# A change to a kernel

A Trainium2 kernel in raw Bass. Each change is traced through the code before it is run; then its result is given, and at the end why.

## The inputs

From the reference program:

~~~python
D_MODEL = 1024
BATCH = 1
SEQ = 512
DEPTH = 2
CHUNK = 64
Q_BLOCK = 128
HEAD_DIM = 64
N_HEADS_DIFF = 4
DIFF_V_DIM = 2 * HEAD_DIM
N_HEADS_SB = 8
N_HEADS_FOX = 8
W_DIFF = N_HEADS_DIFF * DIFF_V_DIM
W_SB = N_HEADS_SB * HEAD_DIM
W_FOX = N_HEADS_FOX * HEAD_DIM
D_MIX = W_DIFF + W_SB + W_FOX
ROT_DIM = HEAD_DIM // 4
ROPE_THETA = 500000.0
NORM_EPS = 1e-6
IN_SPLITS = [W_DIFF, W_DIFF, W_DIFF, W_DIFF,
             W_SB, W_SB, W_SB, W_SB,
             W_FOX, W_FOX, W_FOX, W_FOX,
             N_HEADS_FOX]
D_IN = sum(IN_SPLITS)
GRID_W = 64
CTX_LEN = 256
N_MIXERS = 4
EPS = 1e-6
NEG_INF = -1e30
F32 = jnp.float32
HY_ORDER = 2
HY_SHORT = 3
HY_EMB = 33
HY_FFN = 64
HY_FAST_DECAY = 0.3
HY_SLOW_DECAY = 1.5
HY_TARGET = 1e-2
HY_SHIFT = 0.05
SW_HQ = 16
SW_HKV = 4
SW_REP = SW_HQ // SW_HKV
SW_HD = 64
SW_WINDOW = 128
SW_BLOCK = SW_WINDOW
ROPE_BASE = 10000.0
GD_H = 8
GD_DK = 128
GD_DV = 128
GD_QK = GD_H * GD_DK
GD_V = GD_H * GD_DV
GD_CONV = 3
GD_CHUNK = 64
def setup_inputs(seed=0):
    out = dict(first_inputs(seed))
    for name, value in second_inputs(seed + 1).items():
        if name != "x":
            out[name + "_2"] = value
    return out
def setup_inputs(seed=0):
    import zlib
    import numpy as np
    out = dict(_drawn_inputs(seed))
    spreads = {}
    factors = {'diff_subln': 3.566,
     'ctx_2': 4.753,
     'ada_b_2': 3.944,
     'norm1_w_2': 8.0,
     'norm2_w_2': 39.707,
     'final_norm_w_2': 8.675,
     'hy_b_in_2': 7.938,
     'hy_short_b_2': 7.566,
     'hy_ffn_b1_2': 5.915,
     'hy_ffn_b2_2': 4.331,
     'hy_sin_freq_2': 8.0,
     'hy_b_out_2': 64.0,
     'sw_sink_2': 8.0}
    for name, (base, spread) in spreads.items():
        noise = np.random.default_rng([zlib.crc32(name.encode()), seed]).standard_normal(out[name].shape)
        drawn = base * np.exp(spread * noise) if base else spread * noise
        out[name] = jnp.asarray(drawn.astype(out[name].dtype))
    for name, factor in factors.items():
        out[name] = (out[name] * factor).astype(out[name].dtype)
    return out
~~~

## The kernel

This version passes the check below. Parts that the changes do not touch are left out, as marked.

~~~python
from contextlib import ExitStack
import math
import numpy as np
import concourse.bass as bass
from concourse import mybir
F32 = mybir.dt.float32
BF16 = mybir.dt.bfloat16
ALU = mybir.AluOpType
ACT = mybir.ActivationFunctionType
AX_X = mybir.AxisListType.X
P = 128
D = 1024
KD = D // P
T = 512
TC = 256
# ... lines 16 to 28 left out
    at = 0
# ... lines 30 to 53 left out
    two = lambda a: np.concatenate([a, a], axis=0)
    blk = lambda a: np.block([[a, np.zeros_like(a)], [np.zeros_like(a), a]]).astype(np.float32)
    c["rope"] = np.concatenate([two(rc), two(rs), blk(perm)], axis=1)
    row = np.repeat(np.arange(T // 64, dtype=np.float32), 64)
# ... lines 58 to 79 left out
        tt = np.linspace(0.0, 1.0, L, dtype=np.float32)[:, None]
# ... lines 81 to 96 left out
class Map:
    def __init__(self, at=0):
        self.at = at
    def take(self, n):
        a = self.at
        self.at += n
        return a
# ... lines 104 to 107 left out
        self.last = None
        self.phase = 0
        self.loop = None
    def mark(self, sem=None):
        sem = sem or f"{self.name}_step"
        self.counts[sem] = self.counts.get(sem, 0) + 1
        self.last = (self.sems[sem], self.counts[sem])
        return self.sems[sem]
# ... lines 116 to 118 left out
        self.last = None
# ... lines 120 to 131 left out
    first, last = A.sems["_range"]
# ... lines 133 to 135 left out
    return sum(1 for x in who[:t + 1] if x == who[t])
# ... lines 137 to 144 left out
def build(nc, a, out):
    with ExitStack() as ctx:
        S = {}
# ... lines 148 to 162 left out
        ID_, ON_, GV_, LV_, LS_, MOD_ = (total.take(P), total.take(P), total.take(N_GV), total.take(N_LV),
                                         total.take(DEPTH * N_LV), total.take(2 * 96))
        MISC_ = total.take(96)
        SC_ = total.take(KD * 32)
        IDB_ = total.take(64)
# ... lines 168 to 170 left out
        ps = ctx.enter_context(nc.psum_tensor("ps", [P, 8, 512], F32))
        def v(at, *dims, p=P, p0=0):
            n = int(np.prod(dims))
            x = M[p0:p0 + p, at:at + n]
            if len(dims) == 2:
                x = x.rearrange("p (a b) -> p a b", b=dims[1])
            if len(dims) == 3:
                x = x.rearrange("p (a b c) -> p a b c", b=dims[1], c=dims[2])
            return x
# ... lines 180 to 185 left out
        IDENT, ONES = v(ID_, P), v(ON_, P)
        MISC = v(MISC_, 96)
# ... lines 188 to 190 left out
        IDB = half_words(IDB_, P)
# ... lines 192 to 200 left out
        block = ctx.enter_context(nc.Block())
        eps_col = MISC[:, 0:1]
        one_col = MISC[:, 1:2]
        mm = nc.tensor.matmul
        tr = nc.tensor.transpose
        act = nc.scalar.activation
        tt, ts, stt = nc.vector.tensor_tensor, nc.vector.tensor_scalar, nc.vector.scalar_tensor_tensor
# ... lines 208 to 268 left out
        def act_norm(A, src, sq, rs, n, bank, turn):
# ... lines 270 to 272 left out
            act(rs, ps[:, bank, 0:n], ACT.Sqrt, bias=eps_col, scale=1.0 / D).then_inc(A.mark("rstd"), 1)
# ... lines 274 to 310 left out
        SMALL = MISC[:, 32:96]
# ... lines 312 to 316 left out
        def pe_hyb_proj(A, st):
            A.e.wait_ge(S["rstd"], 1)
            for j in range(len(HK)):
# ... lines 320 to 347 left out
                if j % 4 == 3:
# ... lines 349 to 351 left out
                    if c == 8:
                        A.e.wait_ge(S["m_ready"], 1)
# ... lines 354 to 367 left out
        def dve_mod_cols(A, l, c):
            A.e.wait_ge(S["k_ready"], c + 1)
            nc.vector.transpose(MTURN, ps[:, 4 + c % 2, :]).then_inc(A.mark("m_ready"), 1)
            A.e.wait_ge(*A.last)
            dst = v(MOD_, DEPTH, 96)[:, bass.ds(l, 1), 32 * c:32 * c + 32].rearrange("p o (a b) -> p (o a) b", b=2)
            tt(dst, MTURN.rearrange("p (a b) -> p a b", b=32)[:, :, 0:2],
               lv("ada_b", 16 * c, 16).unsqueeze(2).to_broadcast([P, 16, 2]), ALU.add).then_inc(A.mark(), 1)
        SQ = v(QT_, KD, 512)
        RS = v(TMP_, 512)
        def act_hyb_proj(A, l):
            e = A.e
            act(RS, ps[:, 7, :], ACT.Sqrt, bias=eps_col, scale=1.0 / D).then_inc(A.mark("rstd"), 1)
# ... lines 380 to 384 left out
            for j in range(len(HK)):
# ... lines 386 to 390 left out
                if j == 35:
                    A.e.wait_ge(S["d_ready"], 1)
                    act(SMALL[:, 2:4], ps[:, 7, 0:2], ACT.Exp).then_inc(A.mark("a_ready"), 1)
                if j == 11:
                    FT = SMALLROW
                    A.e.wait_ge(S["b_ready"], 1)
                    act(FT[1], FT[1], ACT.Exp, scale=-1.0).then_inc(A.mark(), 1)
                    A.e.wait_ge(*A.last)
                    act(FT[1], FT[1], ACT.Ln, bias=MISC[0:8, 1:2]).then_inc(A.mark("c_ready"), 1)
            A.e.wait_ge(S["const_in"], 48)
            end_phase(A)
        def dve_forget_arguments(A):
            FT = SMALLROW
            A.e.wait_ge(S["f_ready"], 1)
            ts(FT[0], ps[0:8, 7, :], lv("f_bias", p=8), None, ALU.add).then_inc(A.mark(), 1)
# ... lines 406 to 411 left out
        def dve_forget_sums(A):
# ... lines 413 to 416 left out
            tt(HOT, IDENT[:, 0:8], IDENT[:, 32:40], ALU.add).then_inc(A.mark(), 1)
            A.e.wait_ge(*A.last)
            tt(HOT, HOT, IDENT[:, 64:72], ALU.add).then_inc(A.mark(), 1)
# ... lines 420 to 476 left out
        def dve_rope(A, r):
# ... lines 478 to 483 left out
            tt(x, x, RT, ALU.add).then_inc(A.mark(), 1)
# ... lines 485 to 495 left out
        def pe_attn(A):
            for s in range(len(UN) + LAG):
                if s < len(UN):
                    kind, pair, i = UN[s]
                    if s >= 2:
                        A.e.wait_ge(S["probs"], s - 1)
# ... lines 502 to 512 left out
                    m.then_inc(A.mark("scores"), 1)
                if s >= LAG:
# ... lines 515 to 517 left out
                    if done > 0:
                        A.e.wait_ge(S["turned_out"], done)
                    A.e.wait_ge(S["weights"], u + 1)
                    lo = 512 - (i + 1) * P if kind == 1 else 0
# ... lines 522 to 525 left out
                    m.then_inc(A.mark("turned"), 1)
# ... lines 527 to 530 left out
        def pe_pv(A, hh):
            kind, pair = HEADS[hh]
            A.e.wait_ge(S["turned_out"], NQ * (hh + 1))
# ... lines 534 to 536 left out
            wide = P if kind == 0 else 64
# ... lines 538 to 542 left out
            m.then_inc(A.mark("o_full"), 1)
        def act_attn(A):
            mxn = 0
            for s in range(len(UN) + LAG):
                if s < len(UN):
# ... lines 548 to 551 left out
                    if s >= 4:
                        A.e.wait_ge(S["turned"], s - 3)
                    if kind == 1:
                        A.e.wait_ge(S["scores"], s + 1)
                        act(pset[:, :, 512 - kw:512], ps[:, b0:b0 + 2, 0:kw], ACT.Sigmoid, scale=-1.0).then_inc(A.mark("probs"), 1)
                    else:
                        mxn += 1
                        A.e.wait_ge(S["maxima"], mxn)
                        for c in range(2):
                            at = 2 * (s % 4) + c
                            act(pset[:, c, 0:kw], ps[:, b0 + c, 0:kw], ACT.Exp, bias=SMALL[:, 16 + at:17 + at],
                                accum_out=SMALL[:, 32 + at:33 + at]).then_inc(A.mark("probs" if c else None), 1)
                if s >= LAG:
# ... lines 565 to 567 left out
                    A.e.wait_ge(S["turned"], u + 1)
                    if i == 0 and hh >= 2:
                        A.e.wait_ge(S["o_full"], hh if hh == 4 else hh - 1)
# ... lines 571 to 573 left out
                    act(dst, src, ACT.Copy).then_inc(A.mark("turned_out"), 1)
            end_phase(A)
        def dve_attn(A):
            def evac_o(hh):
                kind, pair = HEADS[hh]
                A.e.wait_ge(S["o_full"], hh + 1)
                if kind == 0:
                    nc.vector.tensor_copy(QT[:, pair, :], ps[:, 6 + hh % 2, :]).then_inc(A.mark("o_out"), 1)
                else:
                    g = GT[:, 4 * kind + pair, :]
                    tt(g, ps[:, 6 + hh % 2, :], g, ALU.mult).then_inc(A.mark("o_out"), 1)
# ... lines 585 to 587 left out
            for s in range(len(UN) + LAG + 1):
                if s < len(UN):
                    kind, pair, i = UN[s]
                    kw = (i + 1) * P
                    if kind != 1:
                        at = 16 + 2 * (s % 4)
                        A.e.wait_ge(S["scores"], s + 1)
                        nc.vector.tensor_reduce(SMALL[:, at:at + 2], ps[:, 2 * (s % 2):2 * (s % 2) + 2, 0:kw], AX_X, ALU.max,
                                                negate=True).then_inc(A.mark("maxima"), 1)
                if 1 <= s <= len(UN):
# ... lines 598 to 603 left out
                    A.e.wait_ge(S["probs"], u + 1)
# ... lines 605 to 612 left out
                    else:
# ... lines 614 to 616 left out
                        if kind == 0:
# ... lines 618 to 621 left out
                            stt(p0, p0, inv[:, 0:1], p1, ALU.mult, ALU.add).then_inc(A.mark("weights"), 1)
# ... lines 623 to 674 left out
        def act_hyb_out(A):
            for h in range(4):
                act(SQS[:, h, :], QT[:, h, :], ACT.Square).then_inc(A.mark("squares"), 1)
            for h in range(4):
                A.e.wait_ge(S["stat"], h + 1)
                act(RSH[:, h, :], ps[:, h, :], ACT.Sqrt, bias=eps_col, scale=1.0 / P).then_inc(A.mark("rstd"), 1)
# ... lines 681 to 684 left out
            act(RS, ps[:, 0, :], ACT.Sqrt, bias=eps_col, scale=1.0 / D).then_inc(A.mark("rstd"), 1)
# ... lines 686 to 689 left out
        def dve_hyb_out(A):
# ... lines 691 to 699 left out
            for k in range(KD):
                stt(YS[:, k, :], YS[:, k, :], lv("g_post", k), RS, ALU.mult, ALU.mult).then_inc(A.mark(), 1)
                scaled = A.last
                if k:
                    tt(XT[:, k - 1, :], XT[:, k - 1, :], YS[:, k - 1, :], ALU.add).then_inc(A.mark("b_ready"), 1)
                A.e.wait_ge(*scaled)
            tt(XT[:, KD - 1, :], XT[:, KD - 1, :], YS[:, KD - 1, :], ALU.add).then_inc(A.mark("b_ready"), 1)
# ... lines 707 to 709 left out
        def act_mod_norm(A, n, sq, rs, layer, which, turn, bank=7):
            L, X, H = side(n)
            act_norm(A, X, sq, rs, L, bank, turn)
            for k in range(KD):
                A.e.wait_ge(S["scaled"], (turn - 1) * KD + k + 1)
                act(H[:, k, :], H[:, k, :], ACT.Identity, bias=mod(layer, which, k, n)).then_inc(A.mark("h_ready"), 1)
        def dve_mod_norm(A, n, sq, rs, layer, which, norm, turn):
            L, X, H = side(n)
# ... lines 718 to 720 left out
            stt(g, sc, 1.0, gv(norm, layer * KD, KD), ALU.add, ALU.mult).then_inc(A.mark(), 1)
# ... lines 722 to 762 left out
        def load_filter_out(e, sem, n):
            c, o = UNITS[n]
            for d in range(2):
                lo = o * 2048 + d * 1024 + c * 512
                e.dma_start(v(W3_, 512, p=64, p0=64 * d), a["hy_ffn_w3_2"][:, lo:lo + 512]).then_inc(sem, 16)
            e.dma_start(FB, a["hy_filter_bias_2"][o:o + 1, c * 512:(c + 1) * 512]).then_inc(sem, 16)
        def pe_filter(A, y, j, m, bank):
            r = 64 * (m % 2)
            lo = j * P
# ... lines 772 to 775 left out
        def dve_filter(A, y, n, j, done, bank, biased=None):
# ... lines 777 to 780 left out
            if j == 0:
                A.e.wait_ge(*A.last)
                tt(y.HE[0:1, 0, 0, :], y.HE[0:1, 0, 0, :], FB, ALU.add).then_inc(A.mark(biased), 1)
        def dve_filter_fold(A, y, j, half):
# ... lines 785 to 787 left out
            if half == 0:
                tt(x0, ra, rb, ALU.add).then_inc(A.mark(), 1)
                tt(x1, ra, rb, ALU.subtract).then_inc(A.mark(), 1)
                A.e.wait_ge(*A.last)
                tt(ra, rc, rd, ALU.add).then_inc(A.mark(), 1)
                tt(rb, rc, rd, ALU.subtract).then_inc(A.mark(), 1)
            else:
                tt(rc, x0, ra, ALU.add).then_inc(A.mark(), 1)
                tt(rd, x0, ra, ALU.subtract).then_inc(A.mark(), 1)
                A.e.wait_ge(*A.last)
                tt(ra, x1, rb, ALU.add).then_inc(A.mark(), 1)
                tt(rb, x1, rb, ALU.subtract).then_inc(A.mark("filter_folded"), 1)
        def act_hy_a(A, y):
# ... lines 801 to 812 left out
            for j in range(24):
# ... lines 814 to 818 left out
                act(y.UT[j % 2][:, 1:L + 1], ps[:, j % 4, 0:L], ACT.Identity, bias=gv("hy_b_in", j)).then_inc(A.mark("act_out"), 1)
# ... lines 820 to 824 left out
        def pe_hy_a(A, y, st):
# ... lines 826 to 830 left out
            for j in range(24):
# ... lines 832 to 846 left out
                for t in range(y.ne):
                    if j == FILTER_AT[t]:
                        if t == 0:
                            A.e.wait_ge(S["const_in"], 16 * 9)
                            A.e.wait_ge(S["i_ready"], 1)
# ... lines 852 to 865 left out
        def dve_hy_a(A, y):
            L = y.L
            dve_mod_norm(A, y.n, v(KS_, KD, L), v(y.Q_, L), 0, 0, "norm1", 1)
            for r in range(2):
# ... lines 870 to 873 left out
                ts(x, src, gv("ffn_b1" if r == 0 else "ffn_b2", p=rows), gv("freq", r, p=rows), ALU.add, ALU.mult).then_inc(A.mark(), 1)
                A.e.wait_ge(*A.last)
                ts(n, x, 1 / TWO_PI, MAGIC, ALU.mult, ALU.add).then_inc(A.mark(), 1)
                A.e.wait_ge(*A.last)
                ts(n, n, -MAGIC, None, ALU.add).then_inc(A.mark(), 1)
                A.e.wait_ge(*A.last)
                stt(x, n, -PI2_HI, x, ALU.mult, ALU.add).then_inc(A.mark(), 1)
                A.e.wait_ge(*A.last)
                stt(x, n, -PI2_LO, x, ALU.mult, ALU.add).then_inc(A.mark(), 1)
# ... lines 883 to 887 left out
            nc.vector.tensor_copy(y.HR, y.H2[:, ::-1]).then_inc(A.mark("i_ready"), 1)
# ... lines 889 to 892 left out
            for j in range(24):
                u, o = y.UT[j % 2], y.U3[:, j, :]
                A.e.wait_ge(S["act_out"], j + 1)
                ts(o, u[:, 1:L + 1], gv("hy_sw", 24 + j), gv("hy_sb", j), ALU.mult, ALU.add).then_inc(A.mark(), 1)
                A.e.wait_ge(*A.last)
                stt(o, u[:, 0:L], gv("hy_sw", j), o, ALU.mult, ALU.add).then_inc(A.mark(), 1)
                A.e.wait_ge(*A.last)
                stt(o, u[:, 2:L + 2], gv("hy_sw", 48 + j), o, ALU.mult, ALU.add).then_inc(A.mark("dve_out"), 1)
# ... lines 901 to 907 left out
        def pe_hy_b(A, y, st):
            ne = y.ne
            def spectrum(n):
# ... lines 911 to 913 left out
                if n:
                    A.e.wait_ge(S["turned_out"], 2 * ne * n)
# ... lines 916 to 931 left out
            def turn(n):
# ... lines 933 to 937 left out
                for j in range(2 * ne):
                    for b in range(4):
                        m = tr(ps[:, j, b * P:(b + 1) * P], y.FOLD[:, j // ne, b, j % ne * P:(j % ne + 1) * P], IDENT)
                    m.then_inc(A.mark("turned"), 1)
            def data(n):
                c, o = UNITS[n]
                A.e.wait_ge(S["turned_out"], 2 * ne * (n + 1))
# ... lines 945 to 956 left out
            def inverse(n):
                KS = y.KS[n % 2]
                for b in range(4):
# ... lines 960 to 975 left out
                    m.then_inc(A.mark("o_full"), 1)
# ... lines 977 to 988 left out
        def act_hy_b(A, y):
            ne = y.ne
            load_filter_out(A.e, S["filter_in"], 1)
            for n in range(-1, LAST + 1):
                if n < LAST:
                    KS = y.KS[(n + 1) % 2]
                    if n >= 1:
                        A.e.wait_ge(S["o_full"], 4 * n)
# ... lines 997 to 1005 left out
                    for j in range(2 * ne):
                        A.e.wait_ge(S["turned"], 2 * ne * (n + 1) + j + 1)
                        act(y.natural(c)[:, j, :], ps[:, j, :], ACT.Copy).then_inc(A.mark("turned_out"), 1)
                if n >= 0:
                    for b in range(4):
                        A.e.wait_ge(S["o_full"], 4 * n + b + 1)
# ... lines 1012 to 1016 left out
        def dve_hy_b(A, y):
            ne, L, H = y.ne, y.L, y.H
            def products(n):
# ... lines 1020 to 1022 left out
                for i in range(2 * ne):
# ... lines 1024 to 1033 left out
                    if i == 0:
                        tt(ki, q[2], q[3], ALU.add).then_inc(A.mark(), 1)
# ... lines 1036 to 1038 left out
                    else:
                        tt(ki, q[2], q[3], ALU.add).then_inc(A.mark("d_ready"), 1)
                    A.e.wait_ge(*A.last)
            def fold(n):
                c = UNITS[n][0]
                for b in range(4):
                    u = y.U3[:, 4 * c + b, :]
                    tt(y.FOLD[:, 0, b, :], u[:, 0:H], u[:, H:L][:, ::-1], ALU.add).then_inc(A.mark(), 1)
# ... lines 1047 to 1052 left out
            def gate(n, b):
# ... lines 1054 to 1057 left out
                tt(z[:, 0:H], pa[:, 1:H + 1], pb[:, 1:H + 1], ALU.add).then_inc(A.mark(), 1)
# ... lines 1059 to 1061 left out
            for n in range(-1, LAST + 1):
# ... lines 1063 to 1068 left out
                if n < 0:
                    A.e.wait_ge(S["turned"], 2 * ne)
# ... lines 1071 to 1091 left out
        def dve_proj_out(A, n, tmp, layer, bias):
            L, X, _ = side(n)
            for b in range(KD):
                A.e.wait_ge(S["psum_full"], b + 1)
                g = mod(layer, 2, b, n)
                if bias:
                    ts(tmp, ps[:, b, 0:L], gv(bias, b), g, ALU.add, ALU.mult).then_inc(A.mark(), 1)
                    A.e.wait_ge(*A.last)
                    tt(X[:, b, :], X[:, b, :], tmp, ALU.add).then_inc(A.mark(), 1)
                    A.e.wait_ge(*A.last)
                else:
                    stt(X[:, b, :], ps[:, b, 0:L], g, X[:, b, :], ALU.mult, ALU.add).then_inc(A.mark(), 1)
# ... lines 1104 to 1116 left out
        GROUP = 4
# ... lines 1118 to 1182 left out
        def act_moe_a(A, m_):
# ... lines 1184 to 1191 left out
            for z, n in enumerate(m_.sides):
                L, _, t0 = m_.side(n)[0:3]
                A.e.wait_ge(S["psum_full"], z + 1)
                act(LOGITS[:, t0 * P:t0 * P + L], ps[0:16, 4 + z, 0:L], ACT.Copy).then_inc(A.mark("act_out"), 1)
            for z, n in enumerate(m_.sides):
                L, _, t0 = m_.side(n)[0:3]
                A.e.wait_ge(S["maxima"], z + 1)
                for t in range(L // P):
                    act(AFF[:, t0 + t, :], ps[:, 6 - z, (t0 + t) * 16:(t0 + t + 1) * 16], ACT.Exp,
                               bias=MISC[:, 48 + t0 + t:49 + t0 + t], accum_out=MISC[:, 56 + t0 + t:57 + t0 + t]).then_inc(A.mark(), 1)
                act(MISC[:, 4:5], MISC[:, 2:3], ACT.Copy).then_inc(A.mark("probs"), 1)
            A.e.wait_ge(S["const_in"], 32)
            end_phase(A)
        def pe_moe_a(A, m_):
# ... lines 1206 to 1216 left out
            for z, n in enumerate(m_.sides):
# ... lines 1218 to 1223 left out
                m.then_inc(A.mark("scores"), 1)
            end_phase(A)
        def dve_moe_a(A, m_):
# ... lines 1227 to 1231 left out
            for z, n in enumerate(m_.sides):
                L, _, t0 = m_.side(n)[0:3]
                nt = L // P
                A.e.wait_ge(S["scores"], z + 1)
                nc.vector.tensor_reduce(MISC[:, 48 + t0:48 + t0 + nt],
                                               ps[:, 6 - z, t0 * 16:(t0 + nt) * 16].rearrange("p (t x) -> p t x", x=16),
                                               AX_X, ALU.max, negate=True).then_inc(A.mark("maxima"), 1)
                A.e.wait_ge(S["probs"], z + 1)
                inv = MISC[:, 64 + t0:64 + t0 + nt]
                nc.vector.reciprocal(inv, MISC[:, 56 + t0:56 + t0 + nt]).then_inc(A.mark(), 1)
# ... lines 1242 to 1247 left out
        def pe_moe_b(A, m_):
# ... lines 1249 to 1254 left out
            for z, n in enumerate(m_.sides):
                H = side(n)[2]
                for t in range(side(n)[0] // P):
                    for half in range(2):
                        if g >= 4:
                            A.e.wait_ge(S["turned_out"], g - 3)
                        for k in range(4):
                            m = tr(ps[:, g % 4, k * P:(k + 1) * P], H[:, half * 4 + k, t * P:(t + 1) * P], IDENT)
                        m.then_inc(A.mark("turned"), 1)
                        g += 1
            for z, n in enumerate(m_.sides):
                L, _, t0 = m_.side(n)[0:3]
                A.e.wait_ge(S["b_ready"], z + 1)
                for t in range(L // P):
                    m = tr(ps[:, 4 + z, (t0 + t) * 16:(t0 + t + 1) * 16], ROW[5][:, (t0 + t) * P:(t0 + t + 1) * P],
                           IDENT[0:16, 0:16])
                m.then_inc(A.mark("c_ready"), 1)
            end_phase(A)
        def act_moe_b(A, m_):
            for z, n in enumerate(m_.sides):
                L, _, t0 = m_.side(n)[0:3]
                A.e.wait_ge(S["a_ready"], z + 1)
                act(ROW[0][:, t0 * P:t0 * P + L], ps[0:16, 6 + z, 0:L], ACT.Copy).then_inc(A.mark("d_ready"), 1)
            g = 0
            for n in m_.sides:
                HN = m_.side(n)[3]
                for t in range(side(n)[0] // P):
                    for half in range(2):
                        A.e.wait_ge(S["turned"], g + 1)
                        act(HN[:, t, half * 512:(half + 1) * 512], ps[:, g % 4, :], ACT.Copy).then_inc(A.mark("turned_out"), 1)
                        g += 1
            end_phase(A)
        def dve_moe_b(A, m_):
            for z, n in enumerate(m_.sides):
# ... lines 1289 to 1304 left out
                nc.vector.tensor_reduce(SM(8), gt, AX_X, ALU.add).then_inc(A.mark(), 1)
                nc.vector.tensor_tensor_scan(ce, one_col[0:16].to_broadcast([16, L]), eq, 0.0, ALU.mult, ALU.add).then_inc(A.mark(), 1)
                A.e.wait_ge(*A.last)
                ts(SM(9), SM(8), -1.0, float(cap), ALU.mult, ALU.add).then_inc(A.mark(), 1)
# ... lines 1309 to 1311 left out
                tt(gt, gt, eq, ALU.add).then_inc(A.mark(), 1)
                A.e.wait_ge(*A.last)
                nc.vector.tensor_tensor_scan(ce, one_col[0:16].to_broadcast([16, L]), gt, 0.0, ALU.mult, ALU.add).then_inc(A.mark(), 1)
# ... lines 1315 to 1317 left out
                ts(sl, sl, -1.0, None, ALU.add).then_inc(A.mark("b_ready"), 1)
            for z, n in enumerate(m_.sides):
# ... lines 1320 to 1330 left out
        def pe_aux(A, m_, spot):
            for n in m_.spots.get(spot, ()):
# ... lines 1333 to 1349 left out
                elif kind == "g":
                    A.e.wait_ge(S["sel_scaled"], i // 2 + 1)
                    for t in range(4):
                        m = tr(ps[:, bank, t * P:(t + 1) * P], SEL[:, t, i * P:(i + 1) * P], IDENT)
                elif kind == "gc":
                    A.e.wait_ge(S["sel_scaled"], i + 1)
                    for t in range(2):
                        m = tr(ps[:, bank, t * P:(t + 1) * P], SELC[:, t, i * P:(i + 1) * P], IDENT)
# ... lines 1358 to 1368 left out
        def act_aux(A, m_, spot):
            for n in m_.spots.get(spot, ()):
# ... lines 1371 to 1375 left out
                if kind == "x":
                    for d in range(2):
                        ins = act(m_.XS[i % 2][:, 2 * j + d, :, 0:CAP_L],
                                  ps[:, bank, 256 * d:256 * d + 256].rearrange("p (e s) -> p e s", s=CAP_L), ACT.Copy)
                        ins.then_inc(A.mark("aux_act" if d else None), 1)
                elif kind == "xc":
                    for d in range(2):
                        ins = act(m_.XS[i % 2][:, 2 * j + d, :, CAP_L:],
                                  ps[:, bank, P * d:P * d + P].rearrange("p (e s) -> p e s", s=CAP_C), ACT.Copy)
                        ins.then_inc(A.mark("aux_act" if d else None), 1)
                elif kind == "g":
                    act(m_.G[i % 2], ps[:, bank, :], ACT.Copy).then_inc(A.mark("aux_act"), 1)
                else:
                    act(m_.GC[i % 2], ps[:, bank, 0:256], ACT.Copy).then_inc(A.mark("aux_act"), 1)
        def dve_aux(A, m_, spot):
            for n in m_.spots.get(spot, ()):
# ... lines 1392 to 1397 left out
                if kind == "y":
                    stt(XT[:, j, :], ps[:, bank, :], mod(m_.layer, 5, j, 0), XT[:, j, :], ALU.mult, ALU.add)\
                        .then_inc(A.mark("aux_dve"), 1)
                else:
                    for d in range(2):
                        k = 2 * j + d
                        stt(CT[:, k, :], ps[:, bank, 256 * d:256 * d + 256], mod(m_.layer, 5, k, 1), CT[:, k, :], ALU.mult, ALU.add)\
# ... lines 1405 to 1408 left out
        def pe_moe_d(A, m_, st):
# ... lines 1410 to 1412 left out
            for e in range(N_EXP):
# ... lines 1414 to 1473 left out
                m.then_inc(A.mark("o_full"), 1)
# ... lines 1475 to 1490 left out
        def pe_turn(A, m_, e, pair):
# ... lines 1492 to 1494 left out
            for k in range(4):
                m = tr(ps[:, 2, k * P:(k + 1) * P], m_.GU[:, k * P:(k + 1) * P], IDENT)
            m.then_inc(A.mark("turned"), 1)
# ... lines 1498 to 1508 left out
        def act_moe_d(A, m_):
            A.e.dma_start(PAIR, a["k_pair"]).then_inc(S["const_in"], 16)
            def copy(e, pair):
                A.e.wait_ge(S["psum_full"], 2 * e + pair + 1)
                if e or pair:
                    A.e.wait_ge(S["turned"], 2 * e + pair)
                act(m_.GU, ps[:, pair, :], ACT.Copy).then_inc(A.mark("act_out"), 1)
            def silu(e, pair):
                A.e.wait_ge(S["turned"], 2 * e + pair + 1)
                if e and pair == 0:
                    A.e.wait_ge(S["o_full"], e)
# ... lines 1520 to 1528 left out
            for e in range(N_EXP):
# ... lines 1530 to 1543 left out
                A.e.wait_ge(S["o_full"], e + 1)
                r = 64 * (e % 2)
                for dh in range(2):
                    act(m_.YE[e // 2 % 2][r:r + 64, dh * 512:(dh + 1) * 512], ps[64 * dh:64 * dh + 64, 7, :], ACT.Copy)\
# ... lines 1548 to 1552 left out
        def dve_moe_d(A, m_):
# ... lines 1554 to 1566 left out
            def scale(group):
                A.e.wait_ge(S["aux_full"], gathered(m_, group) + 1)
                for n in m_.sides:
                    L, cap, t0, _, SEL = m_.side(n)
                    lo = group * GROUP
                    for t in range(L // P):
                        x = SEL[:, t, lo * cap:(lo + GROUP) * cap].rearrange("p (e s) -> p e s", s=cap)
                        g = AFF[:, t0 + t, lo:lo + GROUP].unsqueeze(2).to_broadcast([P, GROUP, cap])
                        last = n == m_.sides[-1] and t == L // P - 1
                        tt(x, x, g, ALU.mult).then_inc(A.mark("sel_scaled" if last else None), 1)
            for e in range(N_EXP):
# ... lines 1578 to 1590 left out
                if m_.ctx:
                    YC = m_.YC[e // GROUP % 2]
                    r = 32 * (e % 4)
                    A.e.wait_ge(S["ctx_o_full"], e + 1)
                    dst = [YC[r:r + 32, dh * 512:(dh + 1) * 512] for dh in range(2)]
                    for dh in range(2):
                        nc.vector.tensor_copy(dst[dh], ps[64 * dh:64 * dh + 32, 5, :]).then_inc(A.mark(), 1)
                    A.e.wait_ge(*A.last)
                    for dh in range(2):
                        tt(dst[dh], ps[64 * dh + 32:64 * dh + 64, 5, :], dst[dh], ALU.add)\
                            .then_inc(A.mark("ctx_o_out" if dh else None), 1)
                dve_aux(A, m_, (e, 5, 1))
            dve_aux(A, m_, "last")
# ... lines 1604 to 1615 stand in the diff
        SQW = lambda L: v(PT_, KD, L)
        SWT = [("q", 0, t) for t in range(8)] + [("k", n, t) for n in (0, 1) for t in range(2)] + \
              [("v", 0, t) for t in range(4)] + [("v", 1, t) for t in range(2)]
        def act_sw_a(A):
            e = A.e
            for dst, src in ((v(AX_, 1024), a["k_axial"][:, 0:1024]), (APM, a["k_axial"][:, 1024:1152]),
                             (v(OS_, 512), a["k_masks"])):
                e.dma_start(dst, src).then_inc(S["const_in"], 16)
            for n in (0, 1):
                L = side(n)[0]
                if n:
                    A.e.wait_ge(S["stat"], n)
                act_mod_norm(A, n, SQW(L), v(RT2_ + 512 * n, L), 1, 0, n + 1, bank=7 - n)
            for j, (w, n, t) in enumerate(SWT):
# ... lines 1630 to 1632 left out
                for i, (dst, src, sc) in enumerate(sw_dests(j)):
                    last = i == len(sw_dests(j)) - 1
                    act(dst, src, ACT.Copy, scale=sc).then_inc(A.mark("act_out" if last else None), 1)
            A.e.wait_ge(S["const_in"], 48)
            end_phase(A)
        def sw_dests(j):
            w, n, t = SWT[j]
            L = (T, TC)[n]
            b = ps[:, j % 4, :]
            if w == "q":
                return [(QS[:, t, :], b, 0.125)]
            if w == "v":
                return [(VS[:, (2 + t) if n == 0 else t, :], b[:, 0:256], 1.0)]
            lo = TC if n == 0 else 0
            return [(K2[r:r + 64, 2 * t + s, lo:lo + L], ps[64 * s:64 * s + 64, j % 4, 0:L], 1.0)
                    for s in range(2) for r in (0, 64)]
        def pe_sw_a(A, st):
            pe_norm(A, SQW(T), T, 7, 1)
            for j, (w, n, t) in enumerate(SWT):
# ... lines 1652 to 1671 left out
                if j == 1:
                    pe_norm(A, SQW(TC), TC, 6, 2)
# ... lines 1674 to 1679 left out
        def dve_sw_a(A):
# ... lines 1681 to 1687 left out
            ts(MISC[:, 80:96], gv("sink", 0, 16), -1.0, None, ALU.mult).then_inc(A.mark(), 1)
            for j in range(len(SWT)):
                if j % 2:
                    A.e.wait_ge(S["psum_full"], j + 1)
                    for i, (dst, src, sc) in enumerate(sw_dests(j)):
# ... lines 1693 to 1697 left out
        SW_ROPE = [QS[:, t, :] for t in range(8)] + [K2[:, g, TC:TC + T] for g in range(4)]
# ... lines 1699 to 1703 left out
                A.e.wait_ge(S["g_ready"], r - 1)
            A.e.wait_ge(S["act_out" if src % 2 == 0 else "dve_out"], src // 2 + 1)
            mm(ps[:, 4 + r % 2, :], APM, SW_ROPE[r], start=True, stop=True).then_inc(A.mark("e_ready"), 1)
        def dve_sw_rope(A, r):
            x = SW_ROPE[r]
            r2 = v(RT2_ + 512 * (r % 2), 512)
            A.e.wait_ge(S["e_ready"], r + 1)
            tt(r2, ps[:, 4 + r % 2, :], AXT[:, 1, :], ALU.mult).then_inc(A.mark("g_ready"), 1)
            tt(x, x, AXT[:, 0, :], ALU.mult).then_inc(A.mark(), 1)
            A.e.wait_ge(*A.last)
            A.e.wait_ge(S["g_ready"], r + 1)
            tt(x, x, r2, ALU.add).then_inc(A.mark(), 1)
# ... lines 1716 to 1769 stand in the diff
            for j in range(5):
                for h in range(2):
                    g, i, _ = SU[4 * w + 2 * h]
                    blocks = [0, 1] + [2 + kb for kb in window(i)]
                    if j < len(blocks):
                        m = mm(ps[64 * h:64 * h + 64, 7, :], VS[:, blocks[j], g * 64:(g + 1) * 64],
                               PT[(2 * w + h) % 4][:, j, :, :], start=(j == 0), stop=(j == len(blocks) - 1))
# ... lines 1777 to 1802 stand in the diff
                A.e.wait_ge(S["o_full"], w + 1)
                for h in range(2):
                    g, i, _ = SU[4 * w + 2 * h]
                    src = ps[64 * h:64 * h + 64, 7, :].rearrange("p (a b q) -> p a b q", a=2, b=2)
                    for rp in range(2):
                        nc.vector.tensor_copy(OS[64 * rp:64 * rp + 64, 2 * g:2 * g + 2, i * P:(i + 1) * P], src[:, :, rp, :])\
                            .then_inc(A.mark("o_out" if h and rp else None), 1)
# ... lines 1810 to 1828 stand in the diff
                    tt(sm, sm, MISC[:, 48 + at:50 + at], ALU.add).then_inc(A.mark(), 1)
                    A.e.wait_ge(*A.last)
# ... lines 1831 to 1850 stand in the diff
            act_norm(A, XT, v(AR_, KD, T), v(AR_ + 4096, T), T, 7, 1)
            for k in range(0, KD, 2):
                A.e.wait_ge(S["a_ready"], k + 2)
                A.e.dma_start(out[:, k:k + 2, :], HTL[:, k:k + 2, :]).then_inc(S["stored"], 16)
            A.e.wait_ge(S["stored"], 16 * KD // 2)
        def dve_final(A):
            dve_squares(A, XT, v(AR_, KD, T))
            dve_recip(A, v(AR_ + 4096, T), 1)
            for k in range(KD):
                stt(HTL[:, k, :], XT[:, k, :], gv("final", k), v(AR_ + 4096, T), ALU.mult, ALU.mult)\
                    .then_inc(A.mark("a_ready"), 1)
        MOES = [Moe(0), Moe(1)]
        H_PHASES = 3
        @block.sync
# ... lines 1865 to 1894 left out
        @block.tensor
# ... lines 1896 to 1925 left out
        @block.scalar
# ... lines 1927 to 1952 left out
        @block.vector
# ... lines 1954 to 1977 left out
        @block.gpsimd
# ... lines 1979 to 1992 left out
def pack_vectors(inp):
# ... lines 1994 to 2010 left out
    cc = np.stack([col(inp["c_2"][0]), col(inp["c_ctx_2"])], axis=2).reshape(P, -1)
# ... lines 2012 to 2017 left out
    g = {
        "c": cc, "pick": pick,
# ... lines 2020 to 2026 left out
        "dft_l": dft(T), "dft_c": dft(TC),
# ... lines 2028 to 2038 left out
def expert_slots(gate, up, down):
# ... lines 2040 to 2042 left out
    for at, (x, y, cx, cy) in enumerate(((g, u, 0, 0), (g, u, 1, 1), (d, d, 0, 1))):
# ... lines 2044 to 2080 left out
~~~

## The check

Each version is built for the chip and then run in the instruction-level simulator with its race detector on. The run must end, and the outputs must be finite and agree with the reference within bounds. A version can fail by a data race, a semaphore race, a deadlock, NaN or inf, wrong values, a read of memory that it has not written, or a refusal by the build. The simulator fills memory that was never written with NaN and refuses most reads of bytes that still belong to an earlier tile.

## Change 1, to the kernel above

~~~diff
--- before.py
+++ after.py
@@ -1604,12 +1604,12 @@
             end_phase(A)
         wm = Map(AR_)
         QS_, K2_, VS_, PT_, PP_, OS_ = (wm.take(4096), wm.take(4 * 768), wm.take(6 * 256), wm.take(2 * 2560),
-                                        wm.take(3 * 1280), wm.take(4096))
+                                        wm.take(4 * 1280), wm.take(4096))
         AX_, AP_, MK_, RT2_ = wm.take(1024), wm.take(P), wm.take(512), wm.take(1024)
         assert wm.at <= AR_END
         QS, K2, VS = v(QS_, 8, 512), v(K2_, 4, 768), v(VS_, 6, 256)
         PT = [v(at + i * 2560, 5, 4, P) for at in (PT_, HT_) for i in range(2)]
-        PW = [v(PP_ + i * 1280, 2, 640) for i in range(3)]
+        PW = [v(PP_ + i * 1280, 1280) for i in range(4)]
         OS = v(OS_, 8, 512)
         AXT, APM = v(AX_, 2, 512), v(AP_, P)
         WMASK = half_words(MK_, 4 * P).rearrange("p (a b) -> p a b", b=P)
@@ -1716,54 +1716,67 @@
         def roped(j):
             return [j - 3] if 3 <= j <= 10 else [j - 4] if 12 <= j <= 15 else []
         SU = [(g, i, rp) for g in range(4) for i in range(NQ) for rp in range(2)]
-        SLAG = 2
+        SLAG = 3
         def window(i):
             return list(range(max(0, i - 1), min(NQ, i + 2)))
+        def width(u):
+            return (2 + len(window(SU[u][1]))) * P
         def fifths(u):
-            return sum(1 for _g, i, _r in SU[:u] if len(window(i)) == 3)
+            return sum(1 for x in range(u) if width(x) == 640)
+        def score_pieces(s, c):
+            lo = TC + window(SU[s][1])[0] * P
+            if width(s) == 512:
+                return [(512 * c, 0, 256), (512 * c + 256, lo, 256)]
+            if c == 0:
+                return [(0, 0, 256), (256, lo, 256), (512, lo + 256, P)]
+            return [(640, 0, 256), (896, lo, P), (1024, lo + P, 256)]
+        def score_cell(s, at, n):
+            return ps[:, 3 * (s % 2) + at // 512, at % 512:at % 512 + n]
+        def scores_of(s):
+            return ps[:, 3 * (s % 2):3 * (s % 2) + 3, :].rearrange("p b n -> p (b n)")[:, 0:2 * width(s)]
         def pe_sw_c(A):
             for s in range(len(SU) + SLAG):
-                if s < len(SU):
-                    g, i, rp = SU[s]
-                    if s:
-                        A.e.wait_ge(S["probs"], s)
-                    w = window(i)
-                    lo = TC + w[0] * P
-                    q = [QS[64 * c:64 * c + 64, 2 * g + rp, i * P:(i + 1) * P] for c in range(2)]
-                    k = [K2[64 * c:64 * c + 64, g, :] for c in range(2)]
-                    for c in range(2):
-                        mm(ps[:, 2 * c, 0:TC], q[c], k[c][:, 0:TC], start=True, stop=True)
-                    for c in range(2):
-                        mm(ps[:, 2 * c, TC:512], q[c], k[c][:, lo:lo + 256], start=True, stop=False)
-                    if len(w) == 3:
-                        for c in range(2):
-                            mm(ps[:, 2 * c + 1, 0:P], q[c], k[c][:, lo + 256:lo + 384], start=True, stop=False)
-                    masked = [(x, 3 if kb < i else 2) for x, kb in enumerate(w) if kb != i]
-                    for c in range(2):
-                        for x, msk in masked:
-                            bb, cc = (2 * c, TC + x * P) if x < 2 else (2 * c + 1, 0)
-                            m = mm(ps[:, bb, cc:cc + P], IDB, WMASK[:, msk, :], start=False, stop=True)
-                    m.then_inc(A.mark("scores"), 1)
-                if s >= SLAG:
-                    u = s - SLAG
-                    g, i, rp = SU[u]
-                    nk = 2 + len(window(i))
+                u = s - SLAG
+                if u >= 0:
                     if u:
-                        A.e.wait_ge(S["turned_out"], u)
+                        A.e.wait_ge(S["turned_out"], 2 * u)
                     if fifths(u):
                         A.e.wait_ge(S["i_ready"], fifths(u))
                     A.e.wait_ge(S["weights"], u + 1)
+                    pe_sw_turn(A, u, 0)
+                if s < len(SU):
+                    g, i, rp = SU[s]
+                    if s >= 2:
+                        A.e.wait_ge(S["probs"], s - 1)
+                    for x in range(len(score_pieces(s, 0))):
+                        for c in range(2):
+                            at, key, n = score_pieces(s, c)[x]
+                            mm(score_cell(s, at, n), QS[64 * c:64 * c + 64, 2 * g + rp, i * P:(i + 1) * P],
+                               K2[64 * c:64 * c + 64, g, key:key + n], start=True, stop=(x == 0))
+                if u >= 4 and u % 4 == 0:
+                    pe_sw_pv(A, u // 4 - 1)
+                if u >= 0:
+                    A.e.wait_ge(S["turned_out"], 2 * u + 1)
+                    pe_sw_turn(A, u, 1)
+                if s < len(SU):
+                    masked = [(x, 3 if kb < i else 2) for x, kb in enumerate(window(i)) if kb != i]
                     for c in range(2):
-                        for j in range(nk):
-                            o = ps[:, 4 + c, j * P:(j + 1) * P] if j < 4 else ps[:, 6, c * P:(c + 1) * P]
-                            m = tr(o, PW[u % 3][:, c, j * P:(j + 1) * P], IDENT)
-                    m.then_inc(A.mark("turned"), 1)
-                    if u % 4 == 0 and u:
-                        pe_sw_pv(A, u // 4 - 1)
+                        for x, msk in masked:
+                            m = mm(score_cell(s, c * width(s) + TC + x * P, P), IDB, WMASK[:, msk, :], start=False, stop=True)
+                    m.then_inc(A.mark("scores"), 1)
+                if u >= 0 and width(u) == 640:
+                    A.e.wait_ge(S["turned_out"], 2 * u + 2)
+                    for c in range(2):
+                        m = tr(ps[:, 6, c * P:(c + 1) * P], PW[u % 4][:, 640 * c + 512:640 * c + 640], IDENT)
+                    m.then_inc(A.mark("m_ready"), 1)
             pe_sw_pv(A, len(SU) // 4 - 1)
             end_phase(A)
+        def pe_sw_turn(A, u, c):
+            for j in range(4):
+                m = tr(ps[:, 6, j * P:(j + 1) * P], PW[u % 4][:, width(u) * c + j * P:width(u) * c + (j + 1) * P], IDENT)
+            m.then_inc(A.mark("turned"), 1)
         def pe_sw_pv(A, w):
-            A.e.wait_ge(S["turned_out"], 4 * (w + 1))
+            A.e.wait_ge(S["turned_out"], 8 * (w + 1))
             A.e.wait_ge(S["i_ready"], fifths(4 * (w + 1)))
             if w:
                 A.e.wait_ge(S["o_out"], w)
@@ -1777,26 +1790,27 @@
             m.then_inc(A.mark("o_full"), 1)
         def act_sw_c(A):
             for s in range(len(SU) + SLAG):
+                u = s - SLAG
+                for c in range(2):
+                    if u >= 0:
+                        g, i, rp = SU[u]
+                        A.e.wait_ge(S["turned"], 2 * u + c + 1)
+                        if u % 4 == 0 and u >= 8 and c == 0:
+                            A.e.wait_ge(S["o_full"], u // 4 - 1)
+                        act(PT[u // 2 % 4][:, 0:4, 2 * rp + c, :], ps[:, 6, :].rearrange("p (j q) -> p j q", q=P), ACT.Copy)\
+                            .then_inc(A.mark("turned_out"), 1)
                 if s < len(SU):
-                    g, i, rp = SU[s]
-                    wd = (2 + len(window(i))) * P
                     A.e.wait_ge(S["maxima"], s + 1)
-                    if s >= 3:
-                        A.e.wait_ge(S["turned"], s - 2)
+                    if s >= 4:
+                        A.e.wait_ge(S["turned"], 2 * (s - 3))
+                        if fifths(s - 3):
+                            A.e.wait_ge(S["m_ready"], fifths(s - 3))
                     at = 2 * (s % 4)
+                    wd = width(s)
                     for c in range(2):
-                        act(PW[s % 3][:, c, 0:wd], ps[:, 2 * c:2 * c + 2, :].rearrange("p a n -> p (a n)")[:, 0:wd], ACT.Exp,
+                        act(PW[s % 4][:, wd * c:wd * c + wd], scores_of(s)[:, wd * c:wd * c + wd], ACT.Exp,
                             bias=MISC[:, 32 + at + c:33 + at + c], accum_out=MISC[:, 40 + at + c:41 + at + c]).then_inc(A.mark(), 1)
                     act(MISC[:, 48 + at:50 + at], MISC[:, 48 + at:50 + at], ACT.Exp).then_inc(A.mark("probs"), 1)
-                if s >= SLAG:
-                    u = s - SLAG
-                    g, i, rp = SU[u]
-                    gi = u // 2
-                    A.e.wait_ge(S["turned"], u + 1)
-                    if u % 4 == 0 and u >= 8:
-                        A.e.wait_ge(S["o_full"], u // 4 - 1)
-                    act(PT[gi % 4][:, 0:4, 2 * rp:2 * rp + 2, :].rearrange("p j c q -> p c j q"),
-                        ps[:, 4:6, :].rearrange("p c (j q) -> p c j q", q=P), ACT.Copy).then_inc(A.mark("turned_out"), 1)
             end_phase(A)
         def dve_sw_c(A):
             def evac_o(w):
@@ -1810,19 +1824,18 @@
             for s in range(len(SU) + SLAG):
                 if s < len(SU):
                     g, i, rp = SU[s]
-                    wd = (2 + len(window(i))) * P
                     at = 2 * (s % 4)
                     nm, sink = MISC[:, 32 + at:34 + at], MISC[:, 80 + 4 * g + 2 * rp:82 + 4 * g + 2 * rp]
                     A.e.wait_ge(S["scores"], s + 1)
-                    nc.vector.tensor_reduce(nm, ps[:, 0:4, :].rearrange("p (c b) n -> p c (b n)", b=2)[:, :, 0:wd], AX_X,
-                                            ALU.max, negate=True).then_inc(A.mark(), 1)
+                    nc.vector.tensor_reduce(nm, scores_of(s).rearrange("p (c n) -> p c n", c=2), AX_X, ALU.max, negate=True)\
+                        .then_inc(A.mark(), 1)
                     A.e.wait_ge(*A.last)
                     tt(nm, nm, sink, ALU.min).then_inc(A.mark(), 1)
                     A.e.wait_ge(*A.last)
                     tt(MISC[:, 48 + at:50 + at], nm, sink, ALU.subtract).then_inc(A.mark("maxima"), 1)
                 if 1 <= s <= len(SU):
                     u = s - 1
-                    wd = (2 + len(window(SU[u][1]))) * P
+                    wd = width(u)
                     at = 2 * (u % 4)
                     A.e.wait_ge(S["probs"], u + 1)
                     sm = MISC[:, 40 + at:42 + at]
@@ -1831,20 +1844,16 @@
                     nc.vector.reciprocal(sm, sm).then_inc(A.mark(), 1)
                     A.e.wait_ge(*A.last)
                     for c in range(2):
-                        x = PW[u % 3][:, c, 0:wd]
+                        x = PW[u % 4][:, wd * c:wd * c + wd]
                         ts(x, x, sm[:, c:c + 1], None, ALU.mult).then_inc(A.mark("weights" if c else None), 1)
-                if s >= SLAG:
-                    u = s - SLAG
+                u = s - SLAG
+                if u >= 0 and width(u) == 640:
                     g, i, rp = SU[u]
-                    gi = u // 2
-                    if len(window(i)) == 3:
-                        A.e.wait_ge(S["turned"], u + 1)
-                        if u >= 8:
-                            A.e.wait_ge(S["o_full"], u // 4 - 1)
-                        nc.vector.tensor_copy(PT[gi % 4][:, 4, 2 * rp:2 * rp + 2, :], ps[:, 6, 0:2 * P].rearrange("p (c q) -> p c q", q=P))\
-                            .then_inc(A.mark("i_ready"), 1)
-                if s >= 7 and (s - 7) % 4 == 0:
-                    evac_o((s - 7) // 4)
+                    A.e.wait_ge(S["m_ready"], fifths(u + 1))
+                    nc.vector.tensor_copy(PT[u // 2 % 4][:, 4, 2 * rp:2 * rp + 2, :], ps[:, 6, 0:2 * P].rearrange("p (c q) -> p c q", q=P))\
+                        .then_inc(A.mark("i_ready"), 1)
+                if u >= 5 and (u - 5) % 4 == 0:
+                    evac_o((u - 5) // 4)
             evac_o(len(SU) // 4 - 1)
             end_phase(A)
         def act_final(A):
~~~

### Trace

1. The diff in order.
- Layout: `PP_` takes 4 * 1280 words instead of 3 * 1280. `PW` becomes four flat 1280-word slots.
- `SLAG` goes from 2 to 3. `width`, `score_pieces`, `score_cell` and `scores_of` are new: unit s owns PSUM banks 3*(s%2) to 3*(s%2)+2.
- `pe_sw_c`: scores double-buffered over banks 0-2 and 3-5, both turns through bank 6, fifth blocks also through bank 6 under `m_ready`. `turned` and `turned_out` now count 2 per unit.
- `pe_sw_pv`: waits for 8*(w+1).
- `act_sw_c`: copies of unit u precede the exps of unit s.
- `dve_sw_c`: the reduce reads `scores_of(s)`, the fifth copy waits on `m_ready`, and its `o_full` wait is removed. `evac_o` is keyed on u.

2. Space. The map sums to 4096+3072+1536+5120+5120+4096+1024+128+512+1024 = 25728 words, 1280 more than before. `AR_END` is in an omitted line, so the assert cannot be evaluated.

3. Does the new PE/ACT order deadlock? At s=0..2, u<0 and PE only writes scores; s=2 waits `probs` >= 1, from the exps of unit 0. At s=3, u=0, turn 0 waits `weights` >= 1, which DVE gives in its step 1. Scores of 3 wait `probs` >= 2. Turn 1 waits `turned_out` >= 1, and ACT step 3 copies c=0 before it waits `maxima` >= 4. The masks then give `scores` 4. No edge points forward. At s=5, u=2 has width 640: its fifth waits `turned_out` >= 6, posted by ACT's c=1 copy before its exp. DVE's copy then posts `i_ready` 1, and PE step 6 waits `fifths(3)` = 1. The counts meet.

4. Last trips: 32 units, s to 34, u to 31. `evac_o` runs at u=5,...,29 for w=0..6, then 7. PE runs pv(w) at u=4w+4, pv(6) at u=28 after `o_out` 6, which evac 5 gives at u=25. Final pv(7) waits `turned_out` >= 64 and `o_out` >= 7. Both are posted without waiting for it.

5. Is `PW[s % 4]` overwritten too early? At s=6 slot 2 held unit 2. ACT waits `turned` >= 6 and `m_ready` >= `fifths(3)` = 1. Both turns and the fifth of unit 2 are done. At s=4 it waits `turned` >= 2, which is unit 0. DVE's scaling precedes through `weights`. The slot is closed.

6. The removed DVE `o_full` wait: unit 10 writes row 4 of `PT[1]`, last read by pv(0). DVE waits `m_ready` >= `fifths(11)`, and PE posts that at u=10 after pv(0) at u=4. The Trainium skill says matmuls start and complete in program order, so the wait covers the read. ACT keeps its own `o_full` wait at u=8 for value 1.

7. Bank 6: turn 0 of u waits `turned_out` 2u and `i_ready` `fifths(u)`. Turn 1 waits 2u+1 and the fifth waits 2u+2. Each writer follows the last reader. Bank 7 is guarded by `o_out`. Scores of s wait `probs` s-1, so the exps of s-2 have left that bank set, and DVE's reduce precedes them through `maxima`.

8. Statistics columns repeat every four units. DVE at s has waited for the probabilities of s-2, so columns of s-4 are free. ACT's accumulators for s follow `maxima` s+1, later in DVE order than the work on s-4.

9. Score columns. Width 512: c=0 fills 0-511 (bank 0) and c=1 fills 512-1023 (bank 1). Width 640: c=0 takes 0-255, 256-511, 512-639; c=1 takes 640-895, 896-1023, 1024-1279. No piece crosses a bank. Mask x=2 for c=1 is at 640+256+256 = 1152, bank 2 column 128. Reads of `scores_of(s)` match both widths.

10. Do the written bits hold when bank 1 is shared? Issue order for 640 is c0@0 (start), c1@640 (start), c0@256, c1@896, c0@512, c1@1024. The start in bank 1 at 640 comes before c0@512, so no partial result is reset. That closes for bank 1. Bank 2 (bank 5 for odd units) receives c1@1024 with `start=(x == 0)` False, and nothing in this phase starts that bank. The earlier version wrote its fifth blocks in banks 1 and 3 with `start=False` in the same manner and passed. The rule of the PSUM page would add onto older scores there, so value errors are an open risk, now covering the diagonal block at columns 0-127 too.

11. Which array rows do these matmuls use? `QS[64 * c:64 * c + 64, ...]` and `K2[64 * c:64 * c + 64, ...]` put c=0 on rows 0-63 and c=1 on rows 64-127: two row tiles, which run concurrently. The removed code wrote c=0 to banks 0 and 1 and c=1 to banks 2 and 3, so the two tiles never met in a bank. Width 512 still keeps them apart, in banks 0 and 1.

12. Unit 2 (g=0, i=1), width 640, bank set 0-2: c1@896 writes bank 1 columns 384-511 from rows 64-127. The very next instruction, c0@512, writes bank 1 columns 0-127 from rows 0-63. Both outputs cover all 128 partitions. Between them stands no wait and no full-height matmul. The Trainium skill (the PSUM page) says different row tiles may not access one PSUM bank at the same time, that software must synchronise them, and that disjoint columns do not help. Queue order does not separate row tiles. For odd unit 3 the pair is in bank 4. Half of the 32 units carry this pair.

13. Do mask matmuls have the same problem? `IDB` spans all 128 rows, so each overlaps both row tiles and is not a second independent tile. Turns and pv also use 128 rows. Only the pair of step 12 is exposed.

14. Weighing. The semaphore protocol closes in steps 3 to 8. The new sharing of bank 1 (bank 4) by two row tiles is not closed by any line, and first occurs at unit 2. The unstarted bank 2 or 5 is second, weakened by the passing version's like use. Expected is a PSUM bank conflict between the two score matmuls; if it is not flagged, the version may pass or give wrong values.

Verdict before the run: it fails with a data race (chance of passing: 39 in 100).

### Result

The version failed with a data race.

~~~text
PsumBankConflict: PSUM bank conflict (core 0): PE WRITE(ps) and the earlier PE WRITE(ps) both use PSUM bank 1, partitions 0-31, and nothing orders them: the earlier instruction is PE instruction #5708 and engine PE is only synchronized with PE instructions through #5698. PSUM collision: two Tensor Engine matmuls from different row tiles (stationary operands at SBUF partitions 64 and 0, tiling mode 64x128) write the same PSUM bank quadrant (partitions 0-127 and 0-127) without ordering. The PE array runs different row tiles of one tiling mode concurrently; on trn2 this is NRT error 1004 (PSUM_COLLISION) at 4 or more fp32 columns per matmul and silently wrong sums at 1-2 columns.
Prior Instruction I-7448 :  PE Matmult out=[dt.float32@ps_set+896:[[4096, 128], [1, 128]]] in=[dt.float32@mem_set+3431818:[[53150, 64], [1, 128]], dt.float32@mem_set+3427594:[[53150, 64], [1, 128]]] start_tensor_calc=True stop_tensor_calc=False tile_size=(64, 128) tile_position=(64, 0) 
Current Instruction I-7449 :  PE Matmult out=[dt.float32@ps_set+512:[[4096, 128], [1, 128]]] in=[dt.float32@mem_set+30474:[[53150, 64], [1, 128]], dt.float32@mem_set+25994:[[53150, 64], [1, 128]]] start_tensor_calc=True stop_tensor_calc=False tile_size=(64, 128) tile_position=(0, 0) 
~~~

## Trying a fix

Step 12 names this fault: the write at `ps_set+896` from rows 64-127 and the one at `ps_set+512` from rows 0-63 share bank 1. #5708 lies beyond the synchronized #5698. A wait must separate them; the printed `start_tensor_calc=True` also requires finishing the mask at 896 first.

~~~diff
--- before.py
+++ after.py
@@ -1754,4 +1754,7 @@
                             mm(score_cell(s, at, n), QS[64 * c:64 * c + 64, 2 * g + rp, i * P:(i + 1) * P],
                                K2[64 * c:64 * c + 64, g, key:key + n], start=True, stop=(x == 0))
+                            if at == 896:
+                                mm(score_cell(s, 896, P), IDB, WMASK[:, 3, :], start=False, stop=True).then_inc(A.mark("e_ready"), 1)
+                                A.e.wait_ge(*A.last)
                 if u >= 4 and u % 4 == 0:
                     pe_sw_pv(A, u // 4 - 1)
@@ -1763,5 +1766,6 @@
                     for c in range(2):
                         for x, msk in masked:
-                            m = mm(score_cell(s, c * width(s) + TC + x * P, P), IDB, WMASK[:, msk, :], start=False, stop=True)
+                            if c == 0 or x or width(s) == 512:
+                                m = mm(score_cell(s, c * width(s) + TC + x * P, P), IDB, WMASK[:, msk, :], start=False, stop=True)
                     m.then_inc(A.mark("scores"), 1)
                 if u >= 0 and width(u) == 640:
~~~

The wait orders both writes of head 1 to bank 1 or 4 before head 0's at 512. The mask at 896 is added before that write's start clears the bank's written bits, so it still accumulates. `e_ready` is otherwise unused in this phase, and each wait follows its own increment. Risks are the left-out reset of that semaphore, the mask's change of array tiling, and a later fault in banks 6 or 7. Passing is more likely than not. Chance of passing: 80 in 100.

The patched version passed the check.

The run confirms the patch as a whole: the self-wait and the early mask were not tested apart. It cures the fault; the patched version was not run on a chip. It gives up the overlap of the two row tiles before the write at 512, and one mask's place after the turns. "A wait must separate them" is too strong: the starting kernel kept the two row tiles in separate banks and needed no wait between them. "requires finishing the mask" is too strong as well: giving the write at 512 `start=False` and the mask at 512 `stop=False` is another way, not run. The reset of `e_ready` stood on left-out lines.

## Why change 1 failed

The rule that decides the case comes from the message and the Trainium skill's PSUM page: different row tiles of one tiling mode may not write one bank quadrant unordered, and disjoint columns do not help. The starting kernel was protected because it kept c=0 in banks 0 and 1 and c=1 in banks 2 and 3. The failing version would harm a chip: message and page both give error 1004 for a collision of this width.

The trace in hindsight. The forecast was right. Step 12 decided it, with the exact pair and bank. Step 10 is false: it says `start=(x == 0)` False, but the code is `start=True, stop=(x == 0)`. Hence "no partial result is reset" fails: c0@512 starts bank 1 after c1@896 and clears that bank's written bits, so by the PSUM page the c=1 mask at 896 would overwrite the score (not run without the early mask). The patched version lacks this fault: that mask is issued before the start at 512. The feared unstarted bank 2 or 5 did not exist, since c1@1024 starts it. Steps 10 and 14 also lean on a like use in the earlier version, but that version wrote its fifth blocks with `start=True, stop=False`. Step 13's "Only the pair of step 12 is exposed" is too narrow: c1@640 also writes bank 1 from rows 64-127, and nothing orders c0@512 after it either. Step 2 rested on an omitted line; the run reached PE, so the build accepted the layout.

To carry over. When score matmuls are repacked across PSUM banks, list for each bank quadrant the row tile, start flag and later accumulating matmuls: two row tiles of one tiling mode need ordering, and a second start must not precede the first group's accumulation.
